# A change to a kernel

A Trainium2 kernel in Tile. Each change is traced through the code before it is run; then its result is given, and at the end why.

## The inputs

From the reference program:

~~~python
D_MODEL = 2048
BATCH = 1
SEQ = 256
DEPTH = 1
N_HEADS = 16
HEAD_DIM = 128
D_LIN = N_HEADS * HEAD_DIM
CONV_QKV = 4
CHUNK = 64
POOL_WINDOWS = (2, 4, 8, 16)
N_POOL_GROUPS = len(POOL_WINDOWS)
D_POOL = D_MODEL
POOL_GROUP_DIM = D_POOL // N_POOL_GROUPS
D_FF = 5632
CONV_FFN = 3
EPS = 1e-6
D_IN_PROJ = 4 * D_LIN + 2 * N_HEADS + D_POOL + 2 * D_MODEL
kernel_name = "hybrid_gdn_pool_convglu_trunk"
_drawn_inputs = setup_inputs
def setup_inputs(seed: int = 0) -> dict:
    key = jax.random.key(seed)
    ks = jax.random.split(key, 20)
    f32 = jnp.float32
    def nrm(k, shape, scale):
        return jax.random.normal(k, shape, f32) * scale
    def gain(k, shape):
        return 1.0 + 0.02 * jax.random.normal(k, shape, f32)
    x = jax.random.normal(ks[0], (BATCH, SEQ, D_MODEL), f32)
    a_init = jax.random.uniform(ks[4], (DEPTH, N_HEADS), f32, 1.0, 16.0)
    dt = jnp.exp(jax.random.uniform(ks[5], (DEPTH, N_HEADS), f32, np.log(1e-3), np.log(1e-1)))
    dt_bias = dt + jnp.log(-jnp.expm1(-dt))
    return {
        "x": x,
        "norm_mix_w": gain(ks[1], (DEPTH, D_MODEL)),
        "w_in": nrm(ks[2], (DEPTH, D_MODEL, D_IN_PROJ), D_MODEL ** -0.5),
        "conv_qkv_w": nrm(ks[3], (DEPTH, CONV_QKV, 3 * D_LIN), CONV_QKV ** -0.5),
        "a_log": jnp.log(a_init),
        "dt_bias": dt_bias,
        "gdn_norm_w": gain(ks[6], (DEPTH, HEAD_DIM)),
        "pool_w": nrm(ks[7], (DEPTH, N_POOL_GROUPS, POOL_GROUP_DIM, POOL_GROUP_DIM), POOL_GROUP_DIM ** -0.5),
        "pool_scale": gain(ks[8], (DEPTH, D_POOL)),
        "w_out": nrm(ks[9], (DEPTH, D_MODEL, D_MODEL), D_MODEL ** -0.5),
        "norm_ffn_w": gain(ks[10], (DEPTH, D_MODEL)),
        "w_up": nrm(ks[11], (DEPTH, D_MODEL, 2 * D_FF), D_MODEL ** -0.5),
        "conv_ffn_w": nrm(ks[12], (DEPTH, CONV_FFN, D_FF), CONV_FFN ** -0.5),
        "conv_ffn_b": nrm(ks[13], (DEPTH, D_FF), 0.02),
        "w_down": nrm(ks[14], (DEPTH, D_FF, D_MODEL), D_FF ** -0.5),
        "norm_final_w": gain(ks[15], (D_MODEL,)),
    }
def setup_inputs(seed=0):
    import zlib
    import numpy as np
    out = dict(_drawn_inputs(seed))
    spreads = {}
    factors = {'norm_mix_w': 3.73,
     'gdn_norm_w': 26.761,
     'pool_scale': 22.147,
     'norm_ffn_w': 15.191,
     'conv_ffn_b': 21.378,
     'norm_final_w': 7.545}
    for name, (base, spread) in spreads.items():
        noise = np.random.default_rng([zlib.crc32(name.encode()), seed]).standard_normal(out[name].shape)
        drawn = base * np.exp(spread * noise) if base else spread * noise
        out[name] = __import__('jax').numpy.asarray(drawn.astype(out[name].dtype))
    for name, factor in factors.items():
        out[name] = (out[name] * factor).astype(out[name].dtype)
    return out
~~~

## The kernel

This version passes the check below. Parts that the changes do not touch are left out, as marked.

~~~python
from contextlib import ExitStack
from itertools import chain
import concourse.bass as bass
import concourse.tile as tile
from concourse import bass_utils, mybir
from concourse._compat import with_exitstack
F32 = mybir.dt.float32
F32R = mybir.dt.float32r
I32 = mybir.dt.int32
AF = mybir.ActivationFunctionType
ALU = mybir.AluOpType
P = 128
S = 256
D = 2048
NH = 16
KD = D // P
DFF = 5632
KF = DFF // P
EPS = 1e-6
WINDOWS = (2, 4, 8, 16)
PAD = 16
NB = 128 + PAD + 128
C_Q, C_K, C_V, C_Z = 0, 2048, 4096, 6144
C_B, C_P, C_GA, C_GB = 8192, 8224, 10272, 12320
B0 = 32
NR = P // B0
AHEAD = 2
WAIT = 5
LATE = (26, 24, 22, 18)
# ... lines 30 to 50 left out
):
    nc = tc.nc
    mm = nc.tensor.matmul
    cpool = ctx.enter_context(tc.tile_pool(name="cpool", bufs=1))
    big = ctx.enter_context(tc.tile_pool(name="big", bufs=1))
    wpool = ctx.enter_context(tc.tile_pool(name="wpool", bufs=3))
    dpool = ctx.enter_context(tc.tile_pool(name="dram", bufs=2, space=bass.MemoryType.DRAM))
    psm = ctx.enter_context(tc.tile_pool(name="psm", bufs=2, space=bass.MemoryType.PSUM))
    psg = ctx.enter_context(tc.tile_pool(name="psg", bufs=4, space=bass.MemoryType.PSUM))
    cnt = [0]
    def nm(s):
        cnt[0] += 1
        return f"{s}_{cnt[0]}"
    def pg(shape=(P, 512)):
        return psg.tile(list(shape), F32, tag="g", name=nm("psg"))
    def cols(w, base, nk):
        return [w[c * 256 : (c + 1) * 256, base : base + 512].rearrange("(k p) f -> p k f", p=P)
                for c in range(nk // 2)]
# ... lines 69 to 81 left out
    NUP = DFF // 512
    TWO = (1, 2, 3, 4, 5, 6, 7, 9)
    chunks_of = [()] + [(1, 0) if c in TWO else (0,) for c in range(1, NUP)]
    UP_PARTS = ("T1", "11", "T2", "21", "T3", "22", "T4")
    up_w = [(cols(w_up[0], 512 * c, KD), cols(w_up[0], DFF + 512 * c, KD)) for c in range(NUP)]
    up_steps = []
    TAIL = 3
    for c in range(NUP):
        kps = [kp for kp in range(KD // 2) if kp // 2 not in chunks_of[c]]
        gate_steps, up_only = ([("plain", c, col, kp) for kp in kps] for col in range(2))
        tail = min(6, len(kps)) if c + 1 in TWO else TAIL
        up_steps += gate_steps[:tail]
        for a, b in zip(gate_steps[tail:], up_only):
# ... lines 95 to 99 left out
        parts = [[("part", c + 1, what, ch) for what in UP_PARTS] for ch in chunks_of[c + 1]]
        if len(rest) == 4:
            up_steps += [rest.pop(0)]
        up_steps += [("loads", c + 1)]
        if c + 1 in TWO:
            first_four = [parts[ch][n] for ch in range(2) for n in (0, 1)] + [parts[ch][2] for ch in range(2)]
            if len(rest) == 3:
                rest = rest[:2] + [None] + rest[2:] + [None, None]
            for a, b in zip(first_four, rest):
# ... lines 109 to 120 left out
    for n, src in enumerate(srcs):
        if isinstance(src, tuple):
            what, ch = src[2:]
            if src[1] not in TWO:
                behind = {"T1": [(n, "T2", 0)], "T2": [(n, "T3", 0), (n, "T4", 0)]}.get(what, [])
            elif src[1] - 1 in TWO:
                behind = {("11", 1): [(n, "T1", 0), (n + 1, "T2", 1)], ("T1", 0): [(n + 1, "T2", 0)],
                          ("T2", 0): [(n, "T3", 1)], ("21", 0): [(n, "T3", 0)],
                          ("T3", 0): [(n, "T4", 1)], ("22", 1): [(n, "T4", 0)]}.get((what, ch), [])
            else:
                behind = {("11", 1): [(n, "T1", 0), (n + 1, "T2", 1)], ("T1", 0): [(n + 1, "T2", 0)],
                          ("T2", 1): [(n, "T3", 1), (n + 1, "T4", 1)],
                          ("T2", 0): [(n, "T3", 0), (n + 1, "T4", 0)]}.get((what, ch), [])
            for at_, sum_, of in behind:
                sums_behind.setdefault(at_, []).append((src[1], sum_, of))
    down = [cols(w_down[0], 512 * c, KF) for c in range(4)]
    SEVEN = ((8, 9, 10, 7), (7, 8, 9, 10))
    PRODUCTS = ("11", "T1", "22", "T3", "T2", "21", "T4")
    DIRECT = [c for c in range(KF // 4) if c not in SEVEN[0]]
    LAST = DIRECT[-2:]
    steps = [[], []]
    kept = {}
    def stream(half, direct, gaps, keeps=()):
        todo = [(kp, c) for d in direct for kp in (2 * d, 2 * d + 1) for c in (2 * half, 2 * half + 1)]
        used = [0]
        def plain(n):
            for _ in range(n):
                kp, c = todo.pop(0)
                steps[half].append(("plain", kp, c))
                srcs.append(down[c][kp])
                used[0] += 1
                if used[0] in keeps:
                    i = keeps.index(used[0])
                    kp, c = ends[4 + i]
                    kept[len(srcs)] = i
                    steps[half].append(("keep",))
                    srcs.append(down[c][kp])
        for (n, behind), chunk in zip(gaps, SEVEN[half]):
            plain(n)
            for i, what in enumerate(PRODUCTS):
                steps[half].append(("part", chunk, what))
                srcs.append((half, chunk, what))
                if i in behind:
                    plain(1)
        plain(len(todo))
    ends = [(2 * d + j, c) for d in LAST for c in (2, 3) for j in range(2)]
    FIVE, FOUR = (1, 2, 3, 4, 5), (1, 3, 4, 6)
    stream(0, DIRECT, ((6, FIVE), (1, FIVE), (1, FOUR), (1, (1, 3, 4))))
    stream(1, DIRECT[:-2], ((3, FIVE), (0, FOUR), (0, FOUR), (0, FOUR)), (8, 12, 16, 20))
    srcs += [down[c][kp] for kp, c in ends[:4]]
    made = []
    taken = [0]
    loads = []
    last_load = [None]
    last_split = [None]
    splits = []
    HALVES = 2
    def weights(ahead=AHEAD):
        begin(taken[0] + ahead + 1)
        taken[0] += 1
        return made[taken[0] - 1]
    def load_part(n, k):
        if n == len(loads):
            if isinstance(srcs[n], tuple):
                loads.append(quarter(*srcs[n]))
                return
            loads.append(wpool.tile(list(srcs[n].shape), F32, tag="raw", name=nm("raw"), bufs=4))
        last_load[0] = nc.sync.dma_start(loads[n][:, k], srcs[n][:, k]).ins
    quarters = {}
    up_quarters = {}
    UP_BUFFER = {"11": 0, "T1": 1, "T2": 1, "T3": 0, "21": 2, "22": 3, "T4": 1}
    UP_HOMES = ((("xt0", "xt1", "xt2", "xt3"), ("hhi8", "hlo8", "hhi9", "hlo9")),
                (("xt0", "xt2", "xt1", "xt3"), ("hhi6", "hlo6", "hhi7", "hlo7")))
    def quad_load(c, n):
        ch, i = n // 4, (1, 0, 3, 2)[n % 4]
        up_quarters[c, ch, i] = fp.tile([P, 2, 512], F32, tag=UP_HOMES[1 - c % 2][ch][i], name=nm("quad"))
        with tc.issue_after(last_load[0]):
            last_load[0] = nc.sync.dma_start(up_quarters[c, ch, i], up_w[c][i % 2][2 * ch + i // 2]).ins
    def up_sum(c, what, ch):
        b11, b12, b21, b22 = (up_quarters.get((c, ch, i)) for i in range(4))
        for out_, plus_, minus_ in {"T1": [(b12, b12, b11)], "T2": [(b12, b22, b12)],
                                    "T3": [(b11, b12, b11)], "T4": [(b12, b21, b12)]}[what]:
            with tc.issue_after(last_split[0]):
                nc.vector.tensor_tensor(out_, plus_, minus_, op=ALU.subtract)
    ORDER = ("11", "12", "22", "21")
    homes = [("xt0", "xt1", "xt2", "xt3"), ("x1a", "x1b", "x2a", "x2b")]
    while len(homes) < 8:
        homes.append((homes[-2][2], homes[-2][3], homes[-1][1], homes[-1][0]))
    asked = [(g, i) for g in range(8) for i in range(4)]
    def next_quarter():
        if asked:
            g, i = asked.pop(0)
            half, chunk, what, home = g // 4, SEVEN[g // 4][g % 4], ORDER[i], homes[g][i]
            r = (fp if home[:2] == "xt" else big).tile([P, 2, 512], F32, tag=home, name=nm("quad"))
            nc.gpsimd.dma_start(r, down[2 * half + int(what[1]) - 1][2 * chunk + int(what[0]) - 1])
            quarters[half, chunk, what] = r
    def quarter(half, chunk, what, ch=0):
        if half == "up":
            return up_quarters[chunk, ch, UP_BUFFER[what]]
        b11, b12, b21, b22 = (quarters.get((half, chunk, w)) for w in ("11", "12", "21", "22"))
        sums = {"T1": (b11, b12, b11), "T3": (b12, b22, b12), "T2": (b22, b22, b11), "T4": (b21, b21, b22)}
        return sums[what] if what in sums else quarters[half, chunk, what]
    def load(n):
        while len(loads) < min(len(srcs), n):
            m = len(loads)
            for k in range(2) if m < HALVES else (slice(None),):
                load_part(m, k)
    def high_half(n, k):
        if k == 0:
            made.append(tuple(wpool.tile([P, 2, 512], F32R, tag=tag, name=nm(tag)) for tag in ("whi", "wlo")))
        if n or k:
            nc.scalar.copy(made[n][0][:, k], loads[n][:, k])
        else:
            nc.vector.tensor_copy(made[n][0][:, k], loads[n][:, k])
    def low_half(n, k):
        hi, lo = made[n]
        nc.vector.tensor_tensor(lo[:, k], loads[n][:, k], hi[:, k].bitcast(F32), op=ALU.subtract)
    def begin_half(n, k):
        high_half(n, k)
        low_half(n, k)
    def begin(n):
        while len(made) < min(len(srcs), n):
            load(len(made) + 1)
            raw = loads[len(made)]
            if isinstance(raw, tuple):
                raw, plus, minus = raw
                nc.vector.tensor_tensor(raw, plus, minus, op=ALU.subtract)
            src = srcs[len(made)]
            shape = list(raw.shape)
            keep = kept.get(len(made))
            hi = wpool.tile(shape, F32R, tag="whi", name=nm("whi")) if keep is None else \
                mtile(keep, shape, F32R, nm("khi"))
            nc.scalar.copy(hi, raw)
            if shape[1] == 8:
                lo = None
                nc.vector.tensor_tensor(hi[:, :, 32:64], raw[:, :, 0:32], hi[:, :, 0:32].bitcast(F32),
                                        op=ALU.subtract)
            else:
                lo = wpool.tile(shape, F32R, tag="wlo", name=nm("wlo")) if keep is None else \
                    mtile(4 + keep, shape, F32R, nm("klo"))
                last_split[0] = nc.vector.tensor_tensor(lo, raw, hi.bitcast(F32), op=ALU.subtract).ins
                splits.append(last_split[0])
            made.append((hi, lo))
            for more in sums_behind.get(len(made) - 1, ()):
                up_sum(*more)
            if isinstance(src, tuple) and src[0] != "up" and src[2] in ("T1", "T3", "T2", "T4"):
                next_quarter()
    side_work = [iter(())]
    def side():
        next(side_work[0], None)
    def drain():
        for _ in side_work[0]:
            pass
    def pm():
        return psm.tile([P, 2, 512], F32, tag="m", name=nm("psm"))
# ... lines 276 to 309 left out
    def merged(ps, dst):
        for f in range(4):
            low_half = fp.tile([P, S], F32, tag="lh", bufs=3, name=nm("lh"))
            nc.scalar.copy(low_half, ps[f][:, 1, :])
            nc.vector.tensor_tensor(dst[:, f, :], ps[f][:, 0, :], low_half, op=ALU.add)
        return dst
    def turned(src):
        out = []
        for f2 in range(2):
            pt = pg([P, 2, S])
            for ff in range(2):
                f = 2 * f2 + ff
                for t in range(2):
                    nc.tensor.transpose(pt[:, ff, t * P : (t + 1) * P], src[:, t, f * P : (f + 1) * P], ident)
            out.append(pt)
        return out
    ones = cpool.tile([P, P], F32, name="ones")
    nc.gpsimd.memset(ones, 1.0)
    ident = cpool.tile([P, P], F32, name="ident")
    nc.gpsimd.affine_select(ident, ones, pattern=[[-1, P]], compare_op=ALU.is_equal, fill=0.0, base=0,
                            channel_multiplier=1)
    epsx = cpool.tile([P, 2], F32, name="epsx")
    nc.gpsimd.memset(epsx, -0.5)
    pr0 = pm()
    def runup(n):
        for _ in range(n):
            mm(pr0[:, 0, :P], ones, ones, start=True, stop=True)
    runup(7)
    def mtile(i, shape, dt, name):
        return big.tile(shape, dt, tag=f"m{i}", name=name)
    mix = tc.tile_pool(name="mix", bufs=1)
    mp = mix.__enter__()
    nmrows = mp.tile([KD, P], F32, tag="w1", name="nmrows")
    rows = nc.scalar.dma_start(nmrows, norm_mix_w[0].rearrange("(r p) -> r p", p=P))
    first = cpool.tile([P, 1], F32, name="first")
    with tc.issue_after(rows.ins):
        nc.scalar.copy(first, ones[:, 0:1])
    x0 = [mtile(c, [P, 2, 512], F32, f"x0_{c}") for c in range(4)]
    def load_x(c, begin=0, end=512):
        nc.sync.dma_start(x0[c][:, :, begin:end],
                          x[0, :, c * 512 + begin : c * 512 + end].rearrange("(t p) d -> p t d", p=P))
# ... lines 351 to 358 left out
    nmw = cpool.tile([P, KD], F32, name="nmw")
    def features(name):
        whole_ = [big.tile([P, 4, 2, S], F32R, tag=f"x{i}", name=f"{name}{i}") for i in (0, 3)]
        first_, last_ = ([w[:, 2 * j : 2 * j + 2] for j in range(2)] for w in whole_)
        between = [big.tile([P, 2, 2, S], F32R, tag=f"x{i}", name=f"{name}{i}") for i in ("1a", "1b", "2a", "2b")]
        return first_ + between + last_
    def both(parts, k):
        return parts[k // 2][:, k % 2]
    xhl = features("xhl")
    def turn_x(c, ks=range(4)):
        pts = []
        for k in (4 * c + k for k in ks):
            pt = pg([P, S])
            for t in range(2):
                nc.tensor.transpose(pt[:, t * P : (t + 1) * P], x0[c][:, t, (k % 4) * P : (k % 4 + 1) * P], ident)
            pts.append((k, pt))
        return pts
    def parts_x(pts):
        for k, pt in pts:
            high, low = (both(xhl, k)[:, n, :] for n in range(2))
            hi = nc.scalar.activation(high, pt, AF.Copy, scale=nmw[:, k : k + 1])
            lo = nc.vector.scalar_tensor_tensor(low, pt, nmw[:, k : k + 1], high.bitcast(F32),
                                                op0=ALU.mult, op1=ALU.subtract)
        return hi.ins, lo.ins
    ssq4 = cpool.tile([P, 2, 4], F32, tag="ssq4", name="ssq4a")
    def square_x(c):
        for t in range(2):
            junk = cpool.tile([P, 512], F32, tag="sqj", name=nm("junk"))
            nc.scalar.activation(junk, x0[c][:, t, :], AF.Square, accum_out=ssq4[:, t, c : c + 1])
    def xh(k, t):
        return both(xhl, k)[:, 0, t * P : (t + 1) * P]
    def xl(k, t):
        return both(xhl, k)[:, 1, t * P : (t + 1) * P]
    ps_k0 = pm()
    def products_k0(c, kks, hi, lo, passes=(0, 1, 2)):
        for w, part in (((hi, xh), (hi, xl), (lo, xh))[n] for n in passes):
            for kk in kks:
                k = 2 * c + kk
                for t in range(2):
                    mm(ps_k0[:, t, :], part(k, t), w[:, kk, :], start=(k == 0 and w is hi and part is xh),
                       stop=(k == KD - 1 and w is lo))
    def tile_k0(c):
        products_k0(c, range(2), *weights(-1))
    with tc.manual_schedule(engines={mybir.EngineType.PE, mybir.EngineType.DVE, mybir.EngineType.Activation}):
        pt = pg()
        nc.tensor.transpose(pt[:, :KD], nmrows, ident[:KD, :KD])
# ... lines 405 to 408 left out
        runup(4)
        products_k0(0, (0,), *made[0], (0,))
        high_half(0, 1)
        parts_x(turn_x(0, (1,)))
        low_half(0, 1)
        products_k0(0, (0,), *made[0], (2, 1))
        pts = turn_x(0, (2, 3))
        parts_x(pts[:1])
        begin_half(1, 0)
        products_k0(0, (1,), *made[0])
        parts_x(pts[1:])
        begin_half(1, 1)
        products_k0(1, (0,), *made[1])
        taken[0] = HALVES
        for c in range(4):
            if c:
# ... lines 425 to 434 left out
            else:
                products_k0(1, (1,), *made[1])
        square_x(3)
    NV = 16 + KF
    V_FFN, V_CB = 0, 16
    vrows = mp.tile([NV, P], F32, tag="th", name="vrows")
    cqrows = mp.tile([96, 2, P], F32, tag="cy", bufs=2, name="cqrows")
    cfrows = mp.tile([66, 2, P], F32, tag="cy", bufs=2, name="cfrows")
    alb = cpool.tile([P, NH], F32, name="alb")
    dtb = cpool.tile([P, NH], F32, name="dtb")
    gwb = mp.tile([P, P], F32, name="gwb")
    with tc.issue_after(last_act):
        nc.scalar.dma_start(cqrows, conv_qkv_w.rearrange("o j (r p) -> (o j r) p", p=P)
                            .rearrange("(a q) p -> q a p", a=2))
# ... lines 449 to 455 left out
    vec = cpool.tile([P, NV], F32, name="vec")
# ... lines 457 to 459 left out
    cqw = cpool.tile([P, 192], F32, name="cqw")
# ... lines 461 to 464 left out
    cfw = cpool.tile([P, 132], F32, name="cfw")
# ... lines 466 to 469 left out
    def scales(g):
        psb = mp.tile([P, 512], F32, tag="psb", name=nm("psb"))
        with tc.issue_after(last_act):
            nc.scalar.dma_start(psb, pool_scale[0, 512 * g : 512 * g + 512].partition_broadcast(P))
        return psb
    last_pow = [None]
    def rstd_rows(ssq, dst):
        ms = cpool.tile([P, 2], F32, name=nm("ms"))
        nc.vector.tensor_scalar(ms, ssq, 1.0 / D, EPS, op0=ALU.mult, op1=ALU.add)
        rs = cpool.tile([P, 2], F32, name=nm("rs"))
# ... lines 480 to 483 left out
        for t in range(2):
            dg = cpool.tile([P, P], F32, tag="diag", bufs=2, name=nm("diag"))
# ... lines 486 to 489 left out
    ssq = cpool.tile([P, 2], F32, name="ssq")
    nc.vector.tensor_reduce(ssq, ssq4, axis=mybir.AxisListType.X, op=ALU.add)
    rs1 = rstd_rows(ssq, None)
    rsh = cpool.tile([P, 2], F32, name="rsh")
    nc.vector.tensor_scalar(rsh, rs1, 0.5, None, op0=ALU.mult)
    rsq = cpool.tile([P, 2], F32, name="rsq")
    nc.vector.tensor_scalar(rsq, rs1, 0.25, None, op0=ALU.mult)
    tri = mp.tile([P, P], F32, name="tri")
    nc.gpsimd.affine_select(tri, ones, pattern=[[1, P]], compare_op=ALU.is_ge, fill=0.0, base=0,
                            channel_multiplier=-1)
    low = mp.tile([P, P], F32, name="low")
    nc.gpsimd.affine_select(low, ones, pattern=[[-1, P]], compare_op=ALU.is_gt, fill=0.0, base=0,
                            channel_multiplier=1)
    idb = mp.tile([P, 8, B0], F32, name="idb")
# ... lines 504 to 508 left out
    tio = mp.tile([P, PAD], F32, name="tio")
    nc.gpsimd.iota(tio, pattern=[[1, PAD]], base=1, channel_multiplier=0, allow_small_or_imprecise_dtypes=True)
    icnt = mp.tile([P, 4, PAD], F32, name="icnt")
# ... lines 512 to 514 left out
    idh = mp.tile([P, P], F32, name="idh")
    nc.vector.tensor_scalar(idh, ident, 0.5, None, op0=ALU.mult)
    id2 = mp.tile([64, 32], F32, name="id2")
    nc.vector.tensor_tensor(id2, ident[:64, 0:32], ident[:64, 32:64], op=ALU.add)
    sel = mp.tile([P, 4, 32], F32, name="sel")
# ... lines 520 to 528 left out
    bat = mp.tile([64, 2, S], F32, tag="w2", name="bat")
# ... lines 530 to 534 left out
    bas = mp.tile([P, 2, 32], F32, name="bas")
    for t in range(2):
        nc.vector.tensor_scalar(bas[:, t, :], pbt[:, t, :], rs1[:, t : t + 1], None, op0=ALU.mult)
    beta = mp.tile([P, 2, NH], F32, name="beta")
    nc.scalar.activation(beta, bas[:, :, 0:NH], AF.Tanh, scale=0.5)
    nc.vector.tensor_scalar(beta, beta, 0.5, 0.5, op0=ALU.mult, op1=ALU.add)
    av = mp.tile([P, 2, NH], F32, name="av")
    nc.vector.tensor_tensor(av, bas[:, :, NH : 2 * NH], dtb.unsqueeze(1).to_broadcast([P, 2, NH]), op=ALU.add)
    na = mp.tile([P, 2, NH], F32, name="na")
    nc.vector.tensor_scalar(na, av, -1.0, None, op0=ALU.mult)
    nc.vector.tensor_tensor(na, na, av, op=ALU.min)
    uu = mp.tile([P, 2, NH], F32, name="uu")
    nc.scalar.activation(uu, na, AF.Exp)
    s1 = mp.tile([P, 2, NH], F32, name="s1")
# ... lines 549 to 551 left out
    s2 = mp.tile([P, 2, NH], F32, name="s2")
    nc.vector.tensor_tensor(s2, s1, s1, op=ALU.mult)
    lp = mp.tile([P, 2, NH], F32, name="lp")
# ... lines 555 to 561 left out
    ea = mp.tile([P, NH], F32, name="ea")
    nc.scalar.activation(ea, alb, AF.Exp)
    nc.vector.tensor_scalar(ea, ea, -1.0, None, op0=ALU.mult)
    glog = mp.tile([P, 2, NH], F32, name="glog")
    nc.vector.tensor_tensor(glog, lp, ea.unsqueeze(1).to_broadcast([P, 2, NH]), op=ALU.mult)
    mid = mp.tile([P, P], F32, tag="jk", name="mid")
    nc.vector.tensor_scalar(mid, tri, tri[:, 63:64], None, op0=ALU.subtract)
    crs = mp.tile([NH, 2, P], F32, name="crs")
    crd = dpool.tile([4, 4 * S], F32, tag="crd", bufs=1, name="crd")
    cumc = mp.tile([P, 2, NH], F32, name="cumc")
    tail = mp.tile([P, NH], F32, name="tail")
    head = mp.tile([P, NH], F32, name="head")
    nhead = mp.tile([P, NH], F32, name="nhead")
# ... lines 575 to 592 left out
    bands = mp.tile([P, NB], F32, name="bands")
    Ta = mp.tile([P, 8, P], F32, name="T")
    TTa = mp.tile([P, 8, P], F32, name="TT")
# ... lines 596 to 609 left out
    half = mp.tile([P, 2, 1], F32, name="half")
# ... lines 611 to 613 left out
    SH = 3
    vrow = dpool.tile([4, SH + S, 512], F32, tag="vrow", bufs=1, name="vrow")
    zr = mp.tile([P, 2, 512], F32, tag="mv", name="zr")
    nc.vector.memset(zr[:SH, 0, :], 0.0)
    for g in range(4):
        with tc.issue_after(last_act):
            nc.scalar.dma_start(vrow[g, 0:SH, :], zr[:SH, 0, :])
    def evict(ps, by=None):
        by = rs1 if by is None else by
        e = mp.tile([P, 2, 512], F32, tag="ev", bufs=1, name=nm("ev"))
        for t in range(2):
            nc.scalar.activation(e[:, t, :], ps[:, t, :], AF.Copy, scale=by[:, t : t + 1])
        return e
    def v_taps(g):
        taps = []
        for n, tag in enumerate(("sz", "yb")):
            tp = mp.tile([P, 2, 512], F32, tag=tag, name=nm("taps"))
            for i in range(2):
                with tc.issue_after(last_load[0]):
                    nc.sync.dma_start(tp[:, i, :], conv_qkv_w[0, 2 * n + i, C_V + 512 * g : C_V + 512 * g + 512]
                                      .partition_broadcast(P))
                taps.append(tp[:, i, :].unsqueeze(1).to_broadcast([P, 2, 512]))
        taps_of[g] = taps
# ... lines 637 to 639 left out
    def v_moved(e, g, vt):
        nc.vector.tensor_tensor(vt, e, taps_of[g][3], op=ALU.mult)
        moved_of[g] = []
        splits_of[g] = len(splits)
        for j in (1, 2, 3):
            m = mp.tile([P, 2, 512], F32, name=nm("mv"), **(dict(tag="cy", bufs=2) if j < 3 else dict(tag="mv")))
            nc.sync.dma_start(m, vrow[g, SH - j : SH - j + S, :].rearrange("(t p) d -> p t d", p=P))
            moved_of[g].append(m)
    def v_conv(g, vt):
        vt = vt.rearrange("p t h d -> p t (h d)")
        for n, (j, m) in enumerate(zip((2, 1, 0), moved_of[g])):
            with tc.issue_after(splits[splits_of[g] + n + (3 if g == 0 else 0)]):
                nc.vector.tensor_tensor(m, m, taps_of[g][j], op=ALU.mult)
            nc.vector.tensor_tensor(vt, vt, m, op=ALU.add)
            yield
        th = mp.tile([P, 2, 512], F32, tag="th", name=nm("th"))
        nc.scalar.activation(th, vt, AF.Tanh)
        yield
        nc.vector.scalar_tensor_tensor(vt, th, 1.0, vt, op0=ALU.add, op1=ALU.mult)
        yield
    def conv_silu(e, kind, g, dst):
        pts = turned(e)
        y = mp.tile([P, 4, S], F32, tag="cy", bufs=2, name=nm("cy"))
# ... lines 663 to 665 left out
            def w(j):
                return cqw[:, j * 48 + r : j * 48 + r + 1]
# ... lines 668 to 674 left out
        th = mp.tile([P, 4, S], F32, tag="th", name=nm("th"))
        nc.scalar.activation(th, y, AF.Tanh)
        yield
        k_conv.append(nc.vector.scalar_tensor_tensor(dst, th, 1.0, y, op0=ALU.add, op1=ALU.mult).ins)
    k_conv = []
    convs = []
    def along(steps, pieces):
        next(pieces, None)
        for _ in steps:
            yield
            next(pieces, None)
    ending = []
    def gdn(g, kq, vt, conv, res):
        ga0 = mp.tile([P, 4, 512], F32, tag="ga0", name=nm("ga0"))
        ga1 = mp.tile([P, 4, 256], F32, tag="ga1", name=nm("ga1"))
        ssk = mp.tile([P, 2, 4], F32, tag="ssk", name=nm("ssk"))
        nk = mp.tile([P, 2, 4], F32, tag="nk", name=nm("nk"))
        sj = mp.tile([P, 2, 4], F32, tag="sj", name=nm("sj"))
        dec0 = mp.tile([P, 4, P], F32, tag="dec0", name=nm("dec0"))
        dec1 = mp.tile([P, 4, P], F32, tag="dec1", name=nm("dec1"))
        crow = mp.tile([P, 4, 2, P], F32, tag="crow", name=nm("crow"))
        with tc.issue_after(last_load[0]):
            nc.sync.dma_start(crow.rearrange("p h t i -> p (h t i)"), crd[g].partition_broadcast(P))
        yield
        def differences(hp):
            for h in (2 * hp, 2 * hp + 1):
                for t in range(2):
                    nc.vector.tensor_scalar(crow[:, h, t, :], crow[:, h, t, :],
                                            cumc[:, t, 4 * g + h : 4 * g + h + 1], 0.0,
                                            op0=ALU.subtract, op1=ALU.min)
# ... lines 705 to 716 left out
        for hp in range(2):
# ... lines 718 to 720 left out
            for h in (h0, h0 + 1):
# ... lines 722 to 725 left out
                jk = mp.tile([P, P], F32, tag="jk", name=nm("jk"))
# ... lines 727 to 751 left out
        def lt(h, t):
            return ga0[:, h, 0:P] if t == 0 else ga1[:, h, 0:P]
        cdd = dpool.tile([8, P, B0], F32, tag="cdd", name=nm("cdd"))
# ... lines 755 to 758 left out
        lb = mp.tile([P, B0, B0], F32, tag="dec0", name=nm("lb"))
# ... lines 760 to 768 left out
        qp = mp.tile([P, 32], F32, tag="qp", name=nm("qp"))
# ... lines 770 to 774 left out
        tb = mp.tile([P, 8, B0], F32, tag="tb", name=nm("tb"))
        tmp = mp.tile([P, 8, B0], F32, tag="tmp", name=nm("tmp"))
# ... lines 777 to 785 left out
        tbd = dpool.tile([32, 4, 8 * B0], F32, tag="tbd", name=nm("tbd"))
# ... lines 787 to 808 left out
        def step(n):
            for _ in range(n if g == 3 else 1):
                yield
        probs = [(t, i) for t in range(2) for i in range(2)]
        T = [Ta.rearrange("p (t h) c -> p t h c", t=2)[:, :, 2 * hp : 2 * hp + 2] for hp in range(2)]
        TT = [TTa.rearrange("p (t h) c -> p t h c", t=2)[:, :, 2 * hp : 2 * hp + 2] for hp in range(2)]
        pairs = [(slice(o, o + 32), slice(o + 32, o + 64)) for o in (0, 64)]
        U = []
        for hp in range(2):
# ... lines 818 to 821 left out
            u = mp.tile([P, 2, 2, 32], F32, tag="U", bufs=2, name=nm("U"))
# ... lines 823 to 827 left out
        ro = mp.tile([P, 2, 4], F32, tag="ro", name=nm("ro"))
# ... lines 829 to 843 left out
        U = []
        for hp in range(2):
# ... lines 846 to 848 left out
            u = mp.tile([P, 2, 2, 64], F32, tag="U", bufs=2, name=nm("U"))
# ... lines 850 to 858 left out
        w1 = mp.tile([P, 4, P], F32, tag="w1", name=nm("w1"))
        w2 = mp.tile([P, 4, P], F32, tag="w2", name=nm("w2"))
# ... lines 861 to 890 left out
        so = mp.tile([P, 2, 4], F32, tag="so", name=nm("so"))
        for t in range(2):
            o2 = mp.tile([P, 4, P], F32, tag="dec1", name=nm("o2"))
# ... lines 894 to 902 left out
    for g in range(4):
        kq = mp.tile([P, 4, 2, S], F32, tag="kq", bufs=1, name=nm("kq"))
# ... lines 905 to 914 left out
        vt = mp.tile([P, 2, 4, P], F32, tag="vt", name=nm("vt"))
        vt2 = vt.rearrange("p t h d -> p t (h d)")
        res = []
        later.append(lambda g=g, kq=kq, vt=vt, res=res, conv=convs[-1]: side_work.__setitem__(
            0, along(gdn(g, kq, vt, v_conv(g, vt), res), conv)))
        v_taps(g)
        if g == 0:
            def after_k(k_conv=k_conv[0]):
                with tc.issue_after(last_pow[0]), tc.issue_after(k_conv):
                    fixed_parts()
# ... lines 925 to 927 left out
        later.append(lambda e=e, g=g, vt2=vt2: v_moved(e, g, vt2))
# ... lines 929 to 947 left out
        def pooled(e=e, g=g, win=win, phi=phi, plo=plo):
            u = mp.tile([P, 4, S], F32, tag="pu", name=nm("pu"))
# ... lines 950 to 952 left out
            while n < win:
                if n * 4 == win:
                    dst = mp.tile([P, 4, S], F32, tag="pa", name=nm("pa"))
# ... lines 956 to 960 left out
            pool = mp.tile([P, 4, S], F32, tag="pa", name=nm("pool"))
# ... lines 962 to 970 left out
        def gate(ps, tag):
            th = mp.tile([P, 2, 512], F32, tag=tag, name=nm("gate"))
            for t in range(2):
                nc.scalar.activation(th[:, t, :], ps[:, t, :], AF.Tanh, scale=rsh[:, t : t + 1])
            return th
        tb = gate(gemm_a(xh, xl, KD), "th")
        yb = mp.tile([P, 2, 512], F32, tag="yb", name=nm("yb"))
# ... lines 978 to 980 left out
        for part in ("pool", "z") if g == 3 else ("z", "pool"):
# ... lines 982 to 985 left out
            else:
                ps = gemm_a(xh, xl, KD)
                sz = mp.tile([P, 2, 512], F32, tag="sz", name=nm("sz"))
# ... lines 989 to 1001 left out
        def gated(sz=sz, res=res, yb=yb):
            po, ro = res[0]
            for t in range(2):
                nc.vector.tensor_tensor(sz[:, t, :], po[t].rearrange("p h d -> p (h d)"), sz[:, t, :], op=ALU.mult)
            for t in range(2):
                for h in range(4):
                    hs = slice(h * P, (h + 1) * P)
                    nc.vector.scalar_tensor_tensor(sz[:, t, hs], sz[:, t, hs], ro[:, t, h : h + 1], yb[:, t, hs],
                                                   op0=ALU.mult, op1=ALU.add)
# ... lines 1011 to 1017 left out
        def mixed(sz=sz, mh=mh, ml=ml):
            for f2, pt in enumerate(turned(sz)):
                fs = slice(2 * f2, 2 * f2 + 2)
                nc.scalar.copy(mh[:, fs, :], pt)
                nc.vector.tensor_tensor(ml[:, fs, :], pt, mh[:, fs, :].bitcast(F32), op=ALU.subtract)
        if g < 3:
            later.append(mixed)
    def at(tiles):
        return lambda k, t: tiles[k // 4][:, k % 4, t * P : (t + 1) * P]
    def end(steps):
        yield from steps
        gated()
        for _ in range(4):
            yield
        mixed()
# ... lines 1033 to 1037 left out
    fp = ctx.enter_context(tc.tile_pool(name="ffn", bufs=1))
    xts = [fp.tile([P, 2, 512], F32, tag=f"xt{c}", name=f"xt{c}") for c in range(4)]
    xt_d = dpool.tile([P, 2, D], F32, tag="xtd", bufs=1, name="xtd")
    def residual(c):
        cs = slice(c * 512, (c + 1) * 512)
        return nc.gpsimd.dma_start(xts[c], x[0, :, cs].rearrange("(t p) d -> p t d", p=P)).ins
# ... lines 1044 to 1046 left out
    ssq4 = cpool.tile([P, 2, 4], F32, tag="ssq4", name="ssq4b")
    for c in range(4):
# ... lines 1049 to 1055 left out
        if c < 2:
            with tc.issue_after(written):
                residual(c + 2)
        for t in range(2):
            jk = cpool.tile([P, 512], F32, tag="sqj", name=nm("sqj"))
# ... lines 1061 to 1081 left out
    ssq2 = cpool.tile([P, 2], F32, name="ssq2")
# ... lines 1083 to 1088 left out
    def four_sums(a11, a12, a21, a22, hi, lo):
        s = fp.tile([P, 4, S], F32, tag="s", name=nm("sums"))
        s1, s2, s3, s4 = (s[:, n].rearrange("p (k s) -> p k s", k=2) for n in range(4))
        nc.vector.tensor_tensor(s1, a21, a22, op=ALU.add)
        nc.vector.tensor_tensor(s2, s1, a11, op=ALU.subtract)
        nc.vector.tensor_tensor(s3, a11, a21, op=ALU.subtract)
        nc.vector.tensor_tensor(s4, a12, s2, op=ALU.subtract)
        nc.scalar.copy(hi, s)
        nc.vector.tensor_tensor(lo, s, hi.bitcast(F32), op=ALU.subtract)
        return hi, lo
    def by_halves(h):
        return [h[:, 2 * j : 2 * j + 2, t * P : (t + 1) * P] for t in range(2) for j in range(2)]
    y_d = {c: dpool.tile([P, 4, S], F32, tag=f"y{c}", bufs=1, name=f"y{c}") for c in (7, 8, 9)}
    def bring(c):
        if c != 10:
            whole[c] = fp.tile([P, 4, S], F32, tag={8: "hlo10", 9: "eu", 7: "y"}[c], name=nm("whole"))
            nc.gpsimd.dma_start(whole[c], y_d[c])
    def half_sums(c):
        if c == 10:
            h = whole[c]
            hi, lo = (fp.tile([P, 4, S], F32R, tag=tag, name=nm("sh")) for tag in ("eg", "eu"))
        else:
            h = whole[c]
            b = fp.tile([P, 2, 4, S], F32R, tag="ups", name="sx") if c == 8 else \
                big.tile([P, 2, 4, S], F32R, tag="x3" if c == 9 else "x0", name="sx")
            hi, lo = b[:, 0], b[:, 1]
        sums_of[c] = four_sums(*by_halves(h), hi, lo)
    def up_sums(ch):
        h = fp.tile([P, 4, S], F32, tag="y", name=nm("whole"))
        for j in range(2):
            part = fhl[2 * ch + j]
            nc.vector.tensor_tensor(h[:, 2 * j : 2 * j + 2], part[:, :, 0, :].bitcast(F32),
                                    part[:, :, 1, :].bitcast(F32), op=ALU.add)
        if ch:
            b = [fp.tile([P, 4, S], F32R, tag=tag, name=nm("ups")) for tag in ("hhi10", "hlo10")]
        else:
            ups_ = fp.tile([P, 2, 4, S], F32R, tag="ups", name="ups")
            b = [ups_[:, 0], ups_[:, 1]]
        return four_sums(*by_halves(h), *b)
    def gate_part(c, pts):
        y = fp.tile([P, 4, S], F32, tag="y", name=nm("y"))
        for f in range(4):
            r = 4 * c + f
            pt = pts[f // 2][:, f % 2, :]
            with tc.issue_after(last_copy[0]) if c < NUP - 1 else ExitStack():
                nc.scalar.activation(y[:, f, :], pt, AF.Identity, scale=cfw[:, 2 * KF + r : 2 * KF + r + 1],
                                     bias=vec[:, V_CB + r : V_CB + r + 1])
            with tc.issue_after(last_sum[0]) if c < NUP - 1 else ExitStack():
                for j in (1, 0):
                    s = 2 - j
# ... lines 1139 to 1145 left out
    def up_part(c, pts):
# ... lines 1147 to 1155 left out
        else:
            hh = fp.tile([P, 4, S], F32R, tag=f"hhi{c}", name=f"hhi{c}")
            hl = fp.tile([P, 4, S], F32R, tag=f"hlo{c}", name=f"hlo{c}")
# ... lines 1159 to 1162 left out
    def products(ps, high, low, w, first, last, cs=slice(0, 512), shared=False):
        for kk in range(2):
            for n, (part_, lhs) in enumerate(((w[0], high), (w[0], low), (w[1], high))):
                mm(ps[:, cs], lhs(kk), part_[:, kk, cs], start=(first and kk == 0 and n == 0),
                   stop=(last and kk == 1 and n == 2), skip_group_check=shared)
    def fh(k, t):
        return both(fhl, k)[:, 0, t * P : (t + 1) * P]
    def fl(k, t):
        return both(fhl, k)[:, 1, t * P : (t + 1) * P]
    def high_first(uses, w, first=False):
        for n in range(2):
            for kk in range(2):
                for ps, high, low in uses:
                    for lhs in (high, low) if n == 0 else (high,):
                        mm(ps, lhs(kk), w[n][:, kk], start=(first and n == 0 and kk == 0 and lhs is high), stop=False,
                           skip_group_check=True)
    def up_product(c, what, ch):
        bank = banks_of.setdefault(c, {})
        begins, ends_ = (ch == chunks_of[c][n] for n in (0, -1))
        if what in ("11", "21", "T4"):
            j, t = {"11": (0, 0), "21": (1, 0), "T4": (1, 1)}[what]
            high, low = (lambda kk, f=f: f(4 * ch + 2 * j + kk, t) for f in (fh, fl))
        else:
            n = {"T1": 0, "T2": 1, "T3": 2, "22": 3}[what]
            high, low = (lambda kk, s=s: s[:, n, kk * P : (kk + 1) * P] for s in up_ups[ch])
        w = weights()
        if not begins:
            pass
        elif what == "T1":
            bank["own"] = pm()[:, 0]
        elif what == "11":
            bank[0, 1] = pg()
        elif what == "21":
            bank[1, 0] = pg()
            last_sum[0] = nc.vector.tensor_tensor(bank[1, 0], bank[0, 1], bank["own"], op=ALU.add).ins
        ps = {"T1": "own", "21": (0, 0), "22": (1, 0)}.get(what, (0, 1))
        high_first([(bank[ps], high, low)], w, what in ("T1", "11") and begins)
        if not ends_:
            pass
        elif what == "T1":
            own = cpool.tile([P, 512], F32, tag="sqj", name=nm("own"))
            nc.scalar.copy(own, bank["own"])
            bank["own"] = own
        elif what == "11":
            bank[0, 0] = pg()
            last_copy[0] = nc.scalar.copy(bank[0, 0], bank[0, 1]).ins
        elif what == "T3":
            bank[1, 1] = pg()
            last_sum[0] = nc.vector.tensor_tensor(bank[1, 1], bank[0, 1], bank["own"], op=ALU.add).ins
    def up_plain(c, col, kp):
# ... lines 1213 to 1218 left out
        if kp == KD // 2 - 1:
            e = fp.tile([P, 2, 512], F32, tag=("eg", "eu")[col], name=nm("e"))
# ... lines 1221 to 1227 left out
    def turned_pair(e):
        both_ = pm()
        out_ = [both_[:, f2].rearrange("p (f s) -> p f s", f=2) for f2 in range(2)]
        for f in range(4):
            for t in range(2):
                nc.tensor.transpose(out_[f // 2][:, f % 2, t * P : (t + 1) * P], e[:, t, f * P : (f + 1) * P], ident)
        return out_
# ... lines 1235 to 1242 left out
    for i, step in enumerate(up_steps):
        if step[0] == "part":
            up_product(*step[1:])
            if step[2] == "T4" and step[3] == chunks_of[step[1]][-1]:
                def elementwise(c=step[1] - 1, gates=gates, ups=ups):
                    yield from gate_part(c, gates)
                    up_part(c, ups)
                    yield
# ... lines 1251 to 1255 left out
        elif step[0] == "plain":
# ... lines 1257 to 1259 left out
            if step[1] == 0 and step[2] == 0 and step[3] in (3, 5):
                with tc.issue_after(last_split[0]):
                    up_ups.append(up_sums(len(up_ups)))
            if step[1] == NUP - 1 and step[2] == 0:
                if step[3] == 2:
                    bring(SEVEN[0][0])
                if step[3] == 5:
                    with tc.issue_after(last_split[0]):
                        half_sums(SEVEN[0][0])
                if 4 <= step[3]:
# ... lines 1270 to 1272 left out
        for n, step in enumerate(up_steps):
            if step[0] == "loads":
                when = (7, 7, 6, 5, 13, 12, 11, 10) if step[1] in TWO else (8, 7, 6, 5)
                for q in sorted(range(len(when)), key=lambda q: -when[q]):
                    if max(n - when[q], 0) == i:
                        quad_load(step[1], q)
                if n - 3 == i:
                    up_sum(step[1], "T1", chunks_of[step[1]][0])
    pe_order.close()
    xts = {}
    nfin = []
    def lh(k, t):
        return at(hhi)(k, t)
    def ll(k, t):
        return at(hlo)(k, t)
    ssq5 = cpool.tile([P, 2, 5], F32, name="ssq5")
    part = cpool.tile([P, 2], F32, name="part")
    rs = cpool.tile([P, 2], F32, name="rsf")
    def block(t, c, cs=slice(0, 512)):
        return xts[c][:, t, cs]
    def plus(t, c, src, cs=slice(0, 512)):
        xs = block(t, c, cs)
        nc.vector.scalar_tensor_tensor(xs, src, rs2[:, t : t + 1], xs, op0=ALU.mult, op1=ALU.add)
    def squared(t, c, n):
        jk = cpool.tile([P, 512], F32, tag="sqj", name=nm("sqj"))
        nc.scalar.activation(jk, block(t, c), AF.Square, accum_out=ssq5[:, t, n : n + 1])
    def weighted(t, c):
        nc.vector.tensor_tensor(block(t, c), block(t, c), nfin[0][:, c * 512 : (c + 1) * 512], op=ALU.mult)
    def direct(ps, kp, t, w, first, last, **more):
        products(ps, lambda kk: lh(2 * kp + kk, t), lambda kk: ll(2 * kp + kk, t), w, first, last, **more)
    OPERAND = {"11": (0, 0), "21": (1, 0), "22": 3, "T1": 0, "T3": 2, "T2": 1, "T4": (1, 1)}
    wk = []
    for hf in range(2):
# ... lines 1306 to 1309 left out
        else:
            own = {(c, t): pg() for c in range(2) for t in range(2)}
            other = [p[:, t] for p in (pm(), pm()) for t in range(2)]
        bank_of = {"21": own[0, 0], "22": own[1, 0], "T4": own[0, 1]}
        if hf:
            bank_of |= zip(("11", "T1", "T2", "T3"), other)
        began = set()
        for n, step in enumerate(steps[hf]):
# ... lines 1318 to 1333 left out
            chunk, what = step[1:]
            if what not in bank_of:
                bank_of[what] = pg()
            if hf and what == "22" and chunk == SEVEN[hf][1]:
                nfin.append(big.tile([P, D], F32, tag="x0", name="nfin"))
# ... lines 1339 to 1341 left out
            if what == "11" and chunk == (SEVEN[0][1], SEVEN[1][3])[hf]:
                late_ = fp.tile([P, 2, 2, 512], F32, tag="ups", name="xtl") if hf else None
                for c in range(2):
                    xts[2 * hf + c] = late_[:, c] if hf else fp.tile([P, 2, 512], F32, tag=f"xt{c}", name=f"xt{c}")
                    nc.gpsimd.dma_start(xts[2 * hf + c], xt_d[:, :, (2 * hf + c) * 512 : (2 * hf + c + 1) * 512])
            if hf == 0 and what == "T2" and chunk != SEVEN[0][-1]:
                with tc.issue_after(last_split[0]):
                    half_sums(SEVEN[0][SEVEN[0].index(chunk) + 1])
            which = OPERAND[what]
# ... lines 1351 to 1353 left out
            else:
                high, low = (lambda kk, s=s, which=which: s[:, which, kk * P : (kk + 1) * P] for s in sums_of[chunk])
            ps = bank_of[what]
            alone = what in ("11", "T1", "T2", "T3")
            products(ps, high, low, w, alone and what not in began, alone and chunk == SEVEN[hf][-1])
            began.add(what)
            if chunk == SEVEN[hf][-1] and what == PRODUCTS[-1]:
                c0, c1 = 2 * hf, 2 * hf + 1
                u = fp.tile([P, 2, 512], F32, tag="y" if hf else "s", name=nm("u"))
                u2, u3 = u[:, 0], u[:, 1]
                nc.scalar.copy(u2, bank_of["11"])
                plus(0, c0, bank_of["11"])
                nc.vector.tensor_tensor(u2, u2, bank_of["T2"], op=ALU.add)
                nc.vector.tensor_tensor(u3, u2, bank_of["T3"], op=ALU.add)
                plus(1, c0, u3)
                nc.vector.tensor_tensor(u2, u2, bank_of["T1"], op=ALU.add)
                plus(0, c1, u2)
                nc.vector.tensor_tensor(u3, u3, bank_of["T1"], op=ALU.add)
                plus(1, c1, u3)
        if hf == 0:
# ... lines 1374 to 1383 left out
    for t in range(2):
        for c in range(2):
            with tc.issue_after(last_split[0]):
                weighted(t, c)
    ws += wk
    late = pm()[:, 0]
    for t in range(2):
        ts = slice(t, t + 1)
        def scaled(c, by, queue):
            xs = block(t, c)
            if by is nc.scalar:
                nc.scalar.activation(xs, xs, AF.Copy, scale=rs[:, ts])
            elif c < 3:
                nc.vector.tensor_scalar(xs, xs, rs[:, ts], None, op0=ALU.mult)
            else:
                nc.vector.scalar_tensor_tensor(xs, xs, rs[:, ts], nfin[0][:, c * 512 : (c + 1) * 512],
                                               op0=ALU.mult, op1=ALU.mult)
            queue.dma_start(out[0, t * P : (t + 1) * P, c * 512 : (c + 1) * 512], xs)
# ... lines 1402 to 1414 left out
        else:
# ... lines 1416 to 1421 left out
            jk = cpool.tile([P, 512], F32, tag="sqj", name=nm("sqj"))
# ... lines 1423 to 1429 left out
        jk = cpool.tile([P, 512], F32, tag="sqj", name=nm("sqj"))
# ... lines 1431 to 1437 left out
_INS = ["x", "norm_mix_w", "w_in", "conv_qkv_w", "a_log", "dt_bias", "gdn_norm_w", "pool_w", "pool_scale",
        "w_out", "norm_ffn_w", "w_up", "conv_ffn_w", "conv_ffn_b", "w_down", "norm_final_w"]
_OUTS = [((1, 256, 2048), "float32")]
def kernel(**inputs):
# ... lines 1442 to 1448 left out
    for name in _INS:
# ... lines 1450 to 1453 left out
        args.append(nc.dram_tensor(f"in_{name}_dram", a.shape, _mybir.dt.from_np(a.dtype), kind="ExternalInput").ap())
    for i, (shape, dtype) in enumerate(_OUTS):
        dt = _mybir.dt.from_np(_np.dtype(dtype))
        args.append(nc.dram_tensor(f"out_{i}_dram", shape, dt, kind="ExternalOutput").ap())
    with _tile.TileContext(nc, schedule_with_timeline_sim=True) as tc:
        kernel_body(tc, *args)
    r = _run(nc, [arrays], core_ids=[0])
    got = tuple(r.results[0][f"out_{i}_dram"] for i in range(len(_OUTS)))
    return got[0]
~~~

## The check

Each version is built for the chip and then run in the instruction-level simulator with its race detector on. The run must end, and the outputs must be finite and agree with the reference within bounds. A version can fail by a data race, a semaphore race, a deadlock, NaN or inf, wrong values, a read of memory that it has not written, or a refusal by the build. The simulator fills memory that was never written with NaN and refuses most reads of bytes that still belong to an earlier tile. Tile gives a tile its slot at its first write; tiles of one tag take their slots in the order in which the code first writes them, while other ready work may be reordered; a deadlock over slots is found when the kernel is built.

## Change 1, to the kernel above

~~~diff
--- before.py
+++ after.py
@@ -174,6 +174,7 @@
     last_load = [None]
     last_split = [None]
     splits = []
+    split_of = {}
     HALVES = 2
     def weights(ahead=AHEAD):
         begin(taken[0] + ahead + 1)
@@ -203,9 +204,9 @@
             with tc.issue_after(last_split[0]):
                 nc.vector.tensor_tensor(out_, plus_, minus_, op=ALU.subtract)
     ORDER = ("11", "12", "22", "21")
-    homes = [("xt0", "xt1", "xt2", "xt3"), ("x1a", "x1b", "x2a", "x2b")]
+    homes = [("xt3", "xt0", "xt2", "xt1"), ("x1a", "x1b", "x2a", "x2b")]
     while len(homes) < 8:
-        homes.append((homes[-2][2], homes[-2][3], homes[-1][1], homes[-1][0]))
+        homes.append((homes[-2][2], homes[-2][0], homes[-1][1], homes[-1][3]))
     asked = [(g, i) for g in range(8) for i in range(4)]
     def next_quarter():
         if asked:
@@ -218,7 +219,7 @@
         if half == "up":
             return up_quarters[chunk, ch, UP_BUFFER[what]]
         b11, b12, b21, b22 = (quarters.get((half, chunk, w)) for w in ("11", "12", "21", "22"))
-        sums = {"T1": (b11, b12, b11), "T3": (b12, b22, b12), "T2": (b22, b22, b11), "T4": (b21, b21, b22)}
+        sums = {"T1": (b11, b12, b11), "T3": (b12, b22, b12), "T2": (b22, b22, b11), "T4": (b11, b21, b22)}
         return sums[what] if what in sums else quarters[half, chunk, what]
     def load(n):
         while len(loads) < min(len(srcs), n):
@@ -260,6 +261,7 @@
                     mtile(4 + keep, shape, F32R, nm("klo"))
                 last_split[0] = nc.vector.tensor_tensor(lo, raw, hi.bitcast(F32), op=ALU.subtract).ins
                 splits.append(last_split[0])
+                split_of[len(made)] = last_split[0]
             made.append((hi, lo))
             for more in sums_behind.get(len(made) - 1, ()):
                 up_sum(*more)
@@ -1363,7 +1365,8 @@
                 u2, u3 = u[:, 0], u[:, 1]
                 nc.scalar.copy(u2, bank_of["11"])
                 plus(0, c0, bank_of["11"])
-                nc.vector.tensor_tensor(u2, u2, bank_of["T2"], op=ALU.add)
+                with tc.issue_after(split_of[taken[0] - 1]):
+                    nc.vector.tensor_tensor(u2, u2, bank_of["T2"], op=ALU.add)
                 nc.vector.tensor_tensor(u3, u2, bank_of["T3"], op=ALU.add)
                 plus(1, c0, u3)
                 nc.vector.tensor_tensor(u2, u2, bank_of["T1"], op=ALU.add)
~~~

### Trace

1. The hunks, in order:
- `split_of = {}`: a Python dict that records DVE instructions.
- `homes[0]` becomes (xt3, xt0, xt2, xt1). The recurrence becomes `(homes[-2][2], homes[-2][0], homes[-1][1], homes[-1][3])`. This touches tags xt0..xt3 and x1a..x2b, each [P,2,512] F32.
- T4's tuple becomes `(b11, b21, b22)`: the output buffer moves from b21 to b11.
- `split_of[len(made)] = last_split[0]` is set before `made.append`.
- The add of `bank_of["T2"]` into u2 goes under `issue_after(split_of[taken[0] - 1])`.

2. Is T4's value unchanged? The order is 11, T1, 22, T3, T2, 21, T4.
- T1 puts b12−b11 into b11.
- T3 puts b22−b12 into b12.
- T2 puts b22−(b12−b11) into b22.
- T4 reads b21, which is still raw, and b22, which holds T2. It gives b21−b22+b12−b11, as before.
- Nothing later in the chunk needs b11: its last reader is T2's subtract, earlier on DVE. T1's ACT copy and DVE split also read it, and Tile tracks that WAR.

The value holds, with three equal-shaped SBUF operands.

3. Does every moved read have its writer? `begin` unpacks `raw, plus, minus = raw` and subtracts into raw. Then `nc.scalar.copy(hi, raw)` and the lo split read b11, which the subtract has just written. b21 comes from its own DMA. The order of `asked` is untouched, so the `quarters` keys exist exactly when they did before.

4. The homes, in (11, 12, 22, 21) order:
- g0 xt3 xt0 xt2 xt1
- g1 x1a x1b x2a x2b
- g2 xt2 xt3 x1b x2b
- g3 x2a x1a xt3 x2b
- g4 x1b xt2 x1a x2b
- g5 xt3 x2a xt2 x2b
- g6 x1a x1b x2a x2b
- g7 xt2 xt3 x1b x2b

No row repeats a tag.

5. Is each home dead when it is reused? Four sums per group make four requests. If g0 alone is requested before the sums, g+1 is requested during g.
- T2 of g1 asks for g2's 22 in x1b, g1's b12, whose last readers are T3's hi and lo, traced earlier.
- T4 of g1 asks for g2's 21 in x2b, g1's b21. Its readers are the "21" split and T4's subtract, both traced before `next_quarter()`.
- T1 and T3 of g2 ask for g3's x2a and g3's... this pairing is off by one and is redone in step 6.

6. Correction: g3's 11 and 12 are requested at g2's T1 and T3. Their homes x2a and x1a are g1's b22 and b11, both last used at g1's T4, which is older. A middle trip is g5 12 in x2a: it was g3's b11, dead after g3's T4, and is requested at g4's T3. The last is g7 21 in x2b, requested at g6's T4, after g6's b21 was read. With the former T4 output in b21 this last reuse would wait on T4's hi and lo; now, of T4's instructions, it waits on the subtract only. Either way the release covers all accessors.

7. Could an earlier initial count deadlock? The exact calls are in left-out lines. From g2 on, a request made sooner would wait on the gpsimd queue for a release by DVE or ACT work whose own quarters precede it on that queue. No printed line makes that work depend on the later quarter, so no cycle appears there.

8. Do the long-lived `xts[0]` and `xts[1]` collide? At g1's "11" they take tags xt0 and xt1, formerly g0's b11 and b12, now its b12 and b21. g0's T4 has a smaller source index, so its subtract is already traced. Rows g1 to g7 contain neither xt0 nor xt1, so the residual stays intact until the output.

9. Does the new `homes[0]` meet live up-projection quads? Chunk 10's quads use xt0, xt2, xt1, xt3, and its parts are placed among chunk 9's steps. The printed conditions bring the down quarters in during chunk 10's plain steps. All four tags have the same kind of previous tenant, and tile releases order the DMA. Sizes are equal, so no space changes.

10. Does `split_of[taken[0] - 1]` exist? T4's shape is [P,2,512], so the `else` branch runs and the key equals its index in `made`. `products(..., w, ...)` has already consumed `weights()`, and the index lies beyond the first two entries made by `begin_half`. No KeyError arises.

11. Can the new edge close a cycle? It points from u2's add back to T4's lo split, both DVE, and the split is traced first. That split waits for loaded quarters and for a wlo slot among three, freed by earlier PE products. Those products write banks already held and do not await u2. u2's copy and the reads of T2, T3 and T1 keep their data dependencies.

12. Forecast: no fault was found. The riskiest access is T4's write over b11, followed by the DMA into b21's home. It is closed by T2's subtract being b11's last consumer and by `next_quarter()` following T4's subtract. The remaining doubt is the left-out request lines.

Verdict before the run: it passes the check (chance of passing: 91 in 100).

### Result

The version passed the check. It also gave the right result on a Trainium2 chip.

## Why change 1 passed

A near version deadlocked:

~~~text
DeadlockException: Deadlock detected!
Tile xtl_12697 (needed by I-12698, InstDMACopy from kernel.py::1348) is waiting for a slot of tag 'ups' of pool 'ffn' (bufs=1); all of that tag's slots are held by sx_11033.
Tile quad_2148_11966 (needed by I-11967, InstDMACopy from kernel.py::216) is waiting for a slot of tag 'xt2' of pool 'ffn' (bufs=1); all of that tag's slots are held by quad_2066_11540.
Tile quad_2077_11603 (needed by I-11604, InstDMACopy from kernel.py::216) is waiting for a slot of tag 'xt0' of pool 'ffn' (bufs=1); all of that tag's slots are held by xt0_11560.
[cut]
~~~

From that version to this one:

~~~diff
--- before.py
+++ after.py
@@ -205,5 +205,5 @@
                 nc.vector.tensor_tensor(out_, plus_, minus_, op=ALU.subtract)
     ORDER = ("11", "12", "22", "21")
-    homes = [("xt0", "xt1", "xt2", "xt3"), ("x1a", "x1b", "x2a", "x2b")]
+    homes = [("xt3", "xt0", "xt2", "xt1"), ("x1a", "x1b", "x2a", "x2b")]
     while len(homes) < 8:
         homes.append((homes[-2][2], homes[-2][0], homes[-1][1], homes[-1][3]))
~~~

The tightest place is tag `xt0`, which has one slot. At the "11" of `SEVEN[0][1]`, `xts[0]` and `xts[1]` take `xt0` and `xt1`. They hold the residual until the output, which needs every later product. So no quarter requested after that may live in those two tags.

The recurrence takes `homes[-2][2]` and `homes[-2][0]`. From `homes[0]` it therefore carries forward positions 2 and 0 only. With `("xt3", "xt0", "xt2", "xt1")` these are xt2 and xt3, and groups 2 to 7 contain neither xt0 nor xt1.

The near version keeps `("xt0", "xt1", "xt2", "xt3")`. Its group 2 becomes xt2, xt0, x1b, x2b, and group 3's third home is xt0 again. The message says `quad_2077_11603` waits for `xt0`, held by `xt0_11560`, which is the residual tile. The quarter is likely group 2's "12". The residual cannot be released before products that need that quarter. The `xt2` and `ups` waits are likely its consequences: later weights never arrive, so earlier tiles are not released.

The new T4 output in b11 is also sound. T2's subtract is the last need for the old b11, and b11's home is requested again only at the next group's T3.

The trace in hindsight. The forecast was right. Step 8 decided it: groups 1 to 7 hold neither xt0 nor xt1. The rows of step 4 recount correctly. Step 5's "this pairing is off by one" is false: under its one-group lead, x2a does belong to group 3's "11", requested at group 2's T1; only the partner x1a was missing. Step 6's pairing is right, but it corrects nothing, since it only completes step 5's. Steps 5 and 6 assume the initial request count, which step 7 leaves open. Step 9 says that printed conditions start the down quarters in chunk 10's plain steps; the printed lines there show only the calls of `bring` and `half_sums` and a bare `if 4 <= step[3]:`, and the call that starts the quarters is in left-out lines. The result settles these doubts for slots, along with step 11's edge. Step 12 ranks T4's write as riskiest, while the near run failed at the homes of step 8.

To carry over. When a recurrence that recycles single-slot tags or its seed row changes, expand every row and compare it with the long-lived tiles that take those tags midway, here `xts` on `xt0` and `xt1`.
